# A change to a kernel

A Trainium2 kernel in raw Bass. Each change is traced through the code before it is run; then its result is given, and at the end why.

## The inputs

From the reference program:

~~~python
D_MODEL = 1024
BATCH = 1
SEQ = 512
DEPTH = 1
CONV_WIDTH = D_MODEL // 2
CONV_KERNEL = 31
N_HEADS = 8
HEAD_DIM = 64
ATT_WIDTH = N_HEADS * HEAD_DIM
N_BRANCH = 2
D_FF = -(-8 * D_MODEL // (3 * 256)) * 256
IN_COLS = 2 * CONV_WIDTH + 3 * ATT_WIDTH + N_BRANCH * D_MODEL
Q_BLOCK = 128
EPS = 1e-6
FOX_HEADS = 8
FOX_WIDTH = FOX_HEADS * HEAD_DIM
DIFF_HEADS = 4
DIFF_QK_DIM = 64
DIFF_V_DIM = 2 * DIFF_QK_DIM
DIFF_WIDTH = DIFF_HEADS * DIFF_V_DIM
MIX_WIDTH = FOX_WIDTH + DIFF_WIDTH
D_FF_2 = ((8 * D_MODEL + 767) // 768) * 256
BLOCK_Q = 128
NEG_INF = -1e30
SPLIT_SIZES = (
    FOX_WIDTH,
    FOX_WIDTH,
    FOX_WIDTH,
    FOX_HEADS,
    2 * DIFF_HEADS * DIFF_QK_DIM,
    2 * DIFF_HEADS * DIFF_QK_DIM,
    DIFF_WIDTH,
)
IN_WIDTH = sum(SPLIT_SIZES)
_drawn_inputs = setup_inputs
def setup_inputs(seed=0):
    out = dict(first_inputs(seed))
    for name, value in second_inputs(seed + 1).items():
        if name != "x":
            out[name + "_2"] = value
    return out
def setup_inputs(seed=0):
    import zlib
    import numpy as np
    out = dict(_drawn_inputs(seed))
    spreads = {}
    factors = {'pre_mix_g': 4.247,
     'post_mix_g': 4.002,
     'pre_ffn_g': 4.256,
     'post_ffn_g': 5.415,
     'conv_b': 4.513,
     'conv_ln_g': 7.31,
     'conv_ln_b': 7.859,
     'mix_norm_g_2': 4.346,
     'lambda_q1_2': 200.0,
     'lambda_k1_2': 4.554,
     'lambda_q2_2': 84.72,
     'lambda_k2_2': 23.272,
     'diff_norm_g_2': 24.225,
     'ffn_norm_g_2': 5.349,
     'final_norm_g_2': 23.182}
    for name, (base, spread) in spreads.items():
        noise = np.random.default_rng([zlib.crc32(name.encode()), seed]).standard_normal(out[name].shape)
        drawn = base * np.exp(spread * noise) if base else spread * noise
        out[name] = __import__('jax').numpy.asarray(drawn.astype(out[name].dtype))
    for name, factor in factors.items():
        out[name] = (out[name] * factor).astype(out[name].dtype)
    return out
~~~

## The kernel

This version passes the check below. Parts that the changes do not touch are left out, as marked.

~~~python
from contextlib import ExitStack
import concourse.bass as bass
from concourse import mybir
P = 128
D = 1024
SEQ = 512
KT = D // P
NB = SEQ // P
HEADS = 8
HD = 64
CT = 512 // P
TAPS = 31
PAD = TAPS - 1
FT = 2816 // P
DH = 4
# ... lines 16 to 27 left out
PLAIN = 3
BY_SEVEN = FT - PLAIN
HALF = KT // 2
TOK = SEQ // 2
# ... lines 32 to 83 left out
def build(nc, t):
    f32, f32r, bf16, i32 = mybir.dt.float32, mybir.dt.float32r, mybir.dt.bfloat16, mybir.dt.int32
    ACT, ALU, AX = mybir.ActivationFunctionType, mybir.AluOpType, mybir.AxisListType
    ctx = ExitStack()
    with ctx:
        top = [(nc.sbuf_base + 63) // 64 * 64]
        def place(name, shape, dt, at=None):
            size = 2 if dt == bf16 else 4
            for s in shape[1:]:
                size *= s
            if at is None:
                at = top[0]
                top[0] += (size + 63) // 64 * 64
            assert at + size <= 229376, name
            return nc.alloc_sbuf_tensor_at(name, shape, dt, offset=at)
        K = 1024
# ... lines 100 to 102 left out
        h_at = top[0]
# ... lines 104 to 131 left out
        t_buf = [place(f"t_buf{i}", [P, SEQ], f32) for i in range(2)]
# ... lines 133 to 138 left out
        A0 = top[0]
# ... lines 140 to 160 left out
        h_f = place("h_f", [P, KT, SEQ], f32, at=A0 + 28 * K)
        quads = [place(f"quads{i}", [P, 7 * SEQ], f32, at=A0 + 48 * K + 14 * K * ((i + BY_SEVEN) % 2))
                 for i in range(2)]
        S_AT = {"s1": 76, "s2": 84, "s4": 92}
        s_hi = {n: place(f"{n}_hi", [P, HALF, TOK], f32r, at=A0 + at * K) for n, at in S_AT.items()}
        s_lo = {n: place(f"{n}_lo", [P, HALF, TOK], f32r, at=A0 + (at + 4) * K) for n, at in S_AT.items()}
        s_f = {n: place(f"{n}_f", [P, HALF, TOK], f32, at=A0 + (at + 4) * K) for n, at in S_AT.items()}
        s_f["s3"] = place("s3_f", [P, HALF, TOK], f32, at=A0 + 24 * K)
        s_hi["s3"], s_lo["s3"] = h_hi[:, 0:HALF, TOK:SEQ], h_lo[:, 0:HALF, TOK:SEQ]
        S_ORDER = ("s1", "s2", "s4", "s3")
# ... lines 171 to 182 left out
        pt_hi = place("pt_hi", [P, WIDE], f32r, at=A0 + 80 * K)
        pt_lo = place("pt_lo", [P, WIDE], f32r, at=A0 + 85 * K)
        sel = place("sel", [P, HEADS, P], f32r, at=A0 + 90 * K)
        fc_hl = place("fc_hl", [P, SEQ], f32r, at=A0 + 94 * K)
# ... lines 187 to 195 stand in the diff
        raw_full = [sem(f"raw_full{i}") for i in range(RAW)]
        ada_in = [sem(f"ada_in{k}") for k in range(KT)]
        x_tile = [sem(f"x_tile{k}") for k in range(KT)]
        raw_used, hi_ready, panel_used, ada_dots_done = (sem("raw_used"), sem("hi_ready"), sem("panel_used"),
                                                         sem("ada_dots_done"))
        cols_in, c_in, x_again, lam_in, out_done = (sem("cols_in"), sem("c_in"), sem("x_again"),
                                                          sem("lam_in"), sem("out_done"))
        c_act, consts, consts2, tri_ready, sel_ready = (sem("c_act"), sem("consts"), sem("consts2"),
                                                        sem("tri_ready"), sem("sel_ready"))
# ... lines 205 to 207 left out
        t_ready, th_ready, h_ready, yt_ready, x_ready = (sem("t_ready"), sem("th_ready"), sem("h_ready"),
                                                         sem("yt_ready"), sem("x_ready"))
        x_even = sem("x_even")
# ... lines 211 to 213 left out
        hi_of = {n: sem(f"hi_of_{n}") for n in ("qk1", "v1", "qk2", "v2", "v3", "qk3")}
        lo_of = {n: sem(f"lo_of_{n}") for n in ("qk1", "v1", "qk2", "v2", "v3", "qk3")}
        v_done = {n: sem(f"v_done_{n}") for n in ("v1", "v2", "v3")}
# ... lines 217 to 219 left out
        x_add = {n: sem(f"x_add_{n}") for n in ("wout_a", "wout_b", "ffn_out2")}
        out_done_of = {n: sem(f"out_done_{n}") for n in ("ffn_out1", "ffn_out2", "wout_a", "wout_b")}
        silu_of, prod_of, act_hi_of, act_lo_of = (
            {n: sem(f"{what}_{n}") for n in ("ffn_in1", "ffn_in2")} for what in ("silu", "prod", "act_hi", "act_lo"))
        quad_in = [sem(f"quad_in{i}") for i in range(2)]
        hf_ready, s_made, s_hi_of, s_lo_of, t_made, unit_lo = (sem("hf_ready"), sem("s_made"), sem("s_hi_of"),
# ... lines 226 to 243 left out
        flog_b, flog_ln, fc_ready = sem("flog_b"), sem("flog_ln"), sem("fc_ready")
# ... lines 245 to 252 left out
        QK2_AT = [0, 1, 3, 4, 5, 6, 7, 8]
        K3_AT = [8, 9, 10, 11, 4, 5, 6, 7]
        QK1_BANK = [0, 1, 2, 3, 4, 5, 6, 7]
        V1_BANK = [3, 4, 5, 6]
        GATE_BANK = [7] * 9 + [0, 1, 2, 7, 0, 1, 2]
# ... lines 258 to 264 stand in the diff
        MS_BANK = {1: 7, 2: 5, 3: 6, 4: 0, 5: 1, 6: 6, 7: 0}
        CV_MEAN, CV_VAR = 3, 4
        ROOT_2, ODD_2 = 2, 4
        BY_KEY = [(0, 0, 512), (1, 512, 896), (2, 896, 1280)]
# ... lines 269 to 278 left out
        def out_last(name, m):
            if m % 4 == 3:
                return panel_used, FIRST[name] + (FT * m + FT - 1) // 8 + 1
# ... lines 282 to 286 left out
        def unit_count(s, j, part):
            return 4 * BY_SEVEN * s + UNIT_N[j, part] + 1
# ... lines 289 to 302 left out
        def _(sp):
# ... lines 304 to 311 left out
            def pair_in(s, j):
                if j >= 2:
                    sp.wait_ge(unit_lo, unit_count(s, j - 2, 2))
                elif s == 1:
                    sp.wait_ge(po_done, HEADS + DH)
# ... lines 317 to 340 left out
        def _(pool):
# ... lines 342 to 363 left out
            nc.gpsimd.tensor_scalar(mod_b[:], col("ada_b", KT, KT), 1.0, None, ALU.add).then_inc(mod_one, 1)
            pool.wait_ge(mod_one, 1)
            for k in range(KT):
                pool.wait_ge(ada_dots_done, 2 * k + 2)
                nc.gpsimd.tensor_scalar(gain[:, 0, k:k + 1], mod[:, KT + k:KT + k + 1], mod_b[:, k:k + 1],
                                        col("pre_mix_g", k), ALU.add, ALU.mult).then_inc(mod_ready, 1)
                nc.gpsimd.tensor_scalar(mod[:, k:k + 1], mod[:, k:k + 1], col("ada_b", k), None, ALU.add)\
                    .then_inc(mod_ready, 1)
            for n, (c, j) in enumerate(SUM_ORDER):
                pool.wait_ge(tap_prod, n + 3)
# ... lines 374 to 395 stand in the diff
            for at in (0, HD):
                nc.gpsimd.iota(pos_i[at:at + 1, :], pattern=[[1, SEQ]], base=0, channel_multiplier=0)\
                    .then_inc(consts2, 1)
            pool.wait_ge(consts2, 4)
            for n, off in enumerate((0, 32, 64, 96)):
                nc.gpsimd.affine_select(out=sel_f[:], in_=sel_f[:], compare_op=ALU.not_equal, fill=-1.0, base=-off,
                                        pattern=[[-1, HEADS], [0, P]], channel_multiplier=1).then_inc(consts2, 1)
                pool.wait_ge(consts2, 5 + n)
            nc.gpsimd.tensor_copy(sel[:], sel_f[:]).then_inc(sel_ready, 1)
            nc.gpsimd.tensor_copy(pos_f[:], pos_i[:]).then_inc(sel_ready, 1)
            pool.wait_ge(sel_ready, 2)
            nc.gpsimd.tensor_copy(pos[:], pos_f[:]).then_inc(sel_ready, 1)
# ... lines 408 to 414 stand in the diff
            def link(ins):
                seq[0] += 1
                ins.then_inc(act_seq, 1)
                act.wait_ge(act_seq, seq[0])
            def tables(n):
                nc.scalar.add_instruction(mybir.InstLoadActFuncSet(name=f"I-{nc.next_id()}", act_func_set_id=n))
            def prepare(name, i):
                while prepared[0] <= min(FIRST[name] + i + AHEAD, N_PANELS - 1):
                    p = prepared[0]
                    if p in UNIT:
                        src, w, made = unit_part(p)
                        act.wait_ge(t_made, made)
                    else:
                        src, w = raw[AT[p] % RAW][:], PANEL
                        act.wait_ge(raw_full[AT[p] % RAW], 16 * (AT[p] // RAW + 1))
                    if SLOT_FREE[p]:
                        act.wait_ge(panel_used, SLOT_FREE[p])
                    nc.scalar.activation(w_hi[SLOT[p]][:, 0:w], src, ACT.Copy).then_inc(hi_ready, 1)
                    prepared[0] += 1
# ... lines 434 to 448 left out
            def h_halves(n, shift_of=None, keep=False, between=None):
                for k in range(KT):
# ... lines 451 to 454 left out
                    else:
                        nc.scalar.activation(h_hi[:, k, :], t_buf[k % 2][:], ACT.Copy).then_inc(th_ready, 1)
                    if keep and shift_of:
                        nc.scalar.activation(h_f[:, k, :], t_buf[k % 2][:], ACT.Identity, bias=shift_of(k))\
                            .then_inc(hf_ready, 1)
                    elif keep:
                        nc.scalar.activation(h_f[:, k, :], t_buf[k % 2][:], ACT.Copy).then_inc(hf_ready, 1)
# ... lines 462 to 490 left out
            for c in range(CT):
# ... lines 492 to 494 left out
                nc.scalar.activation(t_buf[c % 2][:], ps[:, 2 * c + 1, :], ACT.Sigmoid).then_inc(glu_sig, 1)
# ... lines 496 to 592 left out
            for m in range(KT):
                prepare("merge", m + 1)
                act.wait_ge(mg_sum, m + 1)
                nc.scalar.activation(h_hi[:, m, :], t_buf[m % 2][:], ACT.Copy).then_inc(mg_hi, 1)
            act.wait_ge(mg_c, KT)
            nc.scalar.dma_start(x[:], t["x"]).then_inc(x_again, 16)
# ... lines 599 to 610 left out
            for k in range(KT):
                act.wait_ge(*(x_ready, k // 2 + 1) if k % 2 else (x_even, k // 2 + 1))
# ... lines 613 to 615 left out
            def ffn_in(s):
                name, seven = ("ffn_in1", "ffn_in2")[s], SEVENS[s]
                pairs0, units0 = BY_SEVEN * s, 4 * BY_SEVEN * s
                def split(i):
                    act.wait_ge(prod_of[name], i + 1)
                    nc.scalar.activation(act_hi[:, i, :], act_f[:, i, :], ACT.Copy).then_inc(act_hi_of[name], 1)
                def sum_hi(n):
                    act.wait_ge(s_made, 4 * s + n + 1)
                    nc.scalar.activation(s_hi[S_ORDER[n]][:], s_f[S_ORDER[n]][:], ACT.Copy).then_inc(s_hi_of, 1)
                for i in range(PLAIN):
# ... lines 626 to 629 left out
                    nc.scalar.activation(t_buf[i % 2][:], ps[:, 2 * i, :], ACT.Silu).then_inc(silu_of[name], 1)
# ... lines 631 to 636 left out
                def copy_out(to, bank):
                    nc.scalar.activation(to, ps[:, bank, 0:TOK], ACT.Copy).then_inc(part_out, 1)
# ... lines 639 to 648 left out
                act.wait_ge(s_made, 4 * s + 4)
                nc.scalar.activation(s_hi["s3"], s_f["s3"][:], ACT.Copy).then_inc(s_hi_of, 1)
                for j in range(BY_SEVEN):
# ... lines 652 to 682 left out
                    nc.scalar.activation(t_buf[j % 2][:, 0:TOK], t_buf[j % 2][:, 0:TOK], ACT.Silu).then_inc(part_silu, 1)
# ... lines 684 to 686 left out
                act.wait_ge(unit_lo, unit_count(s, BY_SEVEN - 1, 3))
# ... lines 688 to 703 left out
            for k in range(KT):
                act.wait_ge(x_ready, KT // 2 + k + 1)
# ... lines 706 to 708 left out
                if k == 3:
                    prepare("qk2", UNSCALED - 1 - AHEAD)
            prepare("qk2", UNSCALED - AHEAD)
            root(5)
            h_halves(2, between=lambda k: prepare("qk2", UNSCALED + 1 - AHEAD) if k == 0 else None)
            def u_tile(n):
                act.wait_ge(t_ready, 3 * KT + n + 1)
                nc.scalar.activation(m_hi[:, QK[n], :], u_out[n % 2][:], ACT.Copy).then_inc(hi_of["qk2"], 1)
            def flog_parts():
                act.wait_ge(flog_b, 2)
                link(nc.scalar.activation(t_buf[0][:], fc_f[:], ACT.Abs))
                prepare("qk2", UNSCALED + 1)
                link(nc.scalar.activation(t_buf[0][:], t_buf[0][:], ACT.Exp, scale=-1.0))
                nc.scalar.activation(t_buf[0][:], t_buf[0][:], ACT.Ln, bias=1.0).then_inc(flog_ln, 1)
            prepare("qk2", UNSCALED)
# ... lines 724 to 730 stand in the diff
                    j = QK2_AT.index(i)
                    qk_tile("qk2", i, QK2_BANK[i], QK[j], j % 2, m_hi)
            act.wait_ge(lam_dot, 2)
            nc.scalar.activation(lam_s[:, 2:4], lam_s[:, 0:2], ACT.Exp).then_inc(lam_exp, 1)
# ... lines 735 to 760 left out
            v_tiles("v2", v2_hi, V2_BANK)
# ... lines 762 to 783 left out
            def square_head(h):
                act.wait_ge(dn_clamp, h + 1)
                nc.scalar.activation(sq[h % 2][:], t_buf[h % 2][:], ACT.Square).then_inc(dn_sq, 1)
# ... lines 787 to 814 left out
            for m in range(KT):
                if m % 2 == 0:
                    prepare("wout_b", m // 2)
                act.wait_ge(x_add["wout_b"], m + 1)
# ... lines 819 to 830 left out
        def _(dve):
# ... lines 832 to 836 left out
            def feed(name, i, dots=False):
                last = min(FIRST[name] + i + AHEAD, N_PANELS - 1)
                upto = ORDER_AT[last + 1] - 1 if dots else ORDER_AT[last]
                while taken[0] <= upto:
                    kind, q = ORDER[taken[0]]
                    what, j = ITEMS[q] if kind == "item" else (kind, 0)
                    if what == "unit":
                        src, w, _ = unit_part(q)
                        dve.wait_ge(hi_ready, q + 1)
                        nc.vector.tensor_tensor(w_lo[SLOT[q]][:, 0:w], src, w_hi[SLOT[q]][:, 0:w].bitcast(f32),
                                                ALU.subtract).then_inc(unit_lo, 1)
                    elif what == "ada":
                        dve.wait_ge(raw_full[q % RAW], 16 * (q // RAW + 1))
                        nc.vector.scalar_tensor_tensor(out=raw[q % RAW][:], in0=raw[q % RAW][:], scalar=1.0,
                                                       in1=c_all[:], op0=ALU.mult, op1=ALU.mult,
                                                       accum_out=mod[:, j:j + 1]).then_inc(raw_used, 1)
                    else:
                        p = FIRST[what] + j
                        dve.wait_ge(hi_ready, p + 1)
                        nc.vector.tensor_tensor(w_lo[SLOT[p]][:], raw[q % RAW][:], w_hi[SLOT[p]][:].bitcast(f32),
                                                ALU.subtract).then_inc(raw_used, 1)
                    taken[0] += 1
            def first_sums(s, j):
                n = 4 * BY_SEVEN * s + 4 * j
                dve.wait_ge(quad_in[j % 2], 32 * (s * ((BY_SEVEN + 1 - j % 2) // 2) + j // 2 + 1))
                nc.vector.tensor_tensor(quad(j, 1), quad(j, 5), quad(j, 2), ALU.subtract).then_inc(t_made, 1)
                dve.wait_ge(t_made, n + 1)
                nc.vector.tensor_tensor(quad(j, 4), quad(j, 6), quad(j, 1), ALU.subtract).then_inc(t_made, 1)
            def second_sums(s, j):
                n = 4 * BY_SEVEN * s + 4 * j
                nc.vector.tensor_tensor(quad(j, 5), quad(j, 6), quad(j, 5), ALU.subtract).then_inc(t_made, 1)
                dve.wait_ge(t_made, n + 2)
                nc.vector.tensor_tensor(quad(j, 0), quad(j, 3), quad(j, 4), ALU.subtract).then_inc(t_made, 1)
            def normalise(n, n_root, gain_of, shift_of=None, kept=None, between=None):
                def lo(k):
                    dve.wait_ge(th_ready, H_AT[n] + k + 1)
                    if shift_of:
                        nc.vector.scalar_tensor_tensor(out=h_lo[:, k, :], in0=t_buf[k % 2][:], scalar=shift_of(k),
                                                       in1=h_hi[:, k, :].bitcast(f32), op0=ALU.add,
                                                       op1=ALU.subtract).then_inc(h_ready, 1)
                    else:
                        nc.vector.tensor_tensor(h_lo[:, k, :], t_buf[k % 2][:], h_hi[:, k, :].bitcast(f32),
                                                ALU.subtract).then_inc(h_ready, 1)
                dve.wait_ge(rstd_ready, n_root)
                for k in range(KT):
                    if k >= 2:
                        dve.wait_ge(h_ready, H_AT[n] + k - 1)
                    if k >= 2 and kept is not None:
                        dve.wait_ge(hf_ready, KT * kept + k - 1)
# ... lines 886 to 892 left out
            def add_unscaled():
                def add(k):
                    dve.wait_ge(yt_ready, KT + k + 1)
                    nc.vector.tensor_tensor(x[:, k, :], x[:, k, :], t_buf[k % 2][:], ALU.add).then_inc(x_ready, 1)
                def scaled(k):
                    if k >= 2:
                        dve.wait_ge(x_ready, KT // 2 + k - 1)
                    nc.vector.scalar_tensor_tensor(out=t_buf[k % 2][:], in0=y_ffn[:, k, :], scalar=gain[:, 3, k:k + 1],
                                                   in1=rstd[:], op0=ALU.mult, op1=ALU.mult).then_inc(yt_ready, 1)
# ... lines 902 to 918 left out
            def add_normed_2():
                def scaled(k):
                    if k >= 4 and k % 2 == 0:
                        dve.wait_ge(x_even, k // 2 - 1)
                    if k >= 3 and k % 2:
                        dve.wait_ge(x_ready, k // 2)
                    nc.vector.scalar_tensor_tensor(out=ps[:, ODD_2, :] if k % 2 else t_buf[k // 2 % 2][:],
                                                   in0=y_mix[:, k, :], scalar=gain[:, 1, k:k + 1],
                                                   in1=ps[:, ROOT_2, :], op0=ALU.mult, op1=ALU.mult)\
                        .then_inc(yt_ready, 1)
# ... lines 929 to 931 left out
                for k in range(1, KT, 2):
                    if k + 1 < KT:
                        scaled(k + 1)
                    dve.wait_ge(yt_ready, k + 1)
                    nc.vector.tensor_tensor(x[:, k, :], x[:, k, :], ps[:, ODD_2, :], ALU.add).then_inc(x_ready, 1)
                    if k + 2 < KT:
                        scaled(k + 2)
            def add_square(n, opens=False):
# ... lines 940 to 944 left out
                else:
                    nc.vector.tensor_tensor(acc[:], acc[:], sq[n % 2][:], ALU.add).then_inc(sq_used, 1)
# ... lines 947 to 959 left out
            def qk_lo_tile(name, i, bank, to, j, hi, lo, n):
                dve.wait_ge(hi_of[name], n)
                nc.vector.scalar_tensor_tensor(out=lo[:, to, :], in0=ps[:, bank, :], scalar=qk_scale[:, j:j + 1],
                                               in1=hi[:, to, :].bitcast(f32), op0=ALU.mult, op1=ALU.subtract)\
                    .then_inc(lo_of[name], 1)
            def v_tiles(name, hi, lo, banks):
                for tt in range(NB):
                    dve.wait_ge(hi_of[name], tt + 1)
                    nc.vector.tensor_tensor(lo[:, tt, :], ps[:, banks[tt], :], hi[:, tt, :].bitcast(f32),
                                            ALU.subtract).then_inc(lo_of[name], 1)
# ... lines 970 to 981 left out
            def first_lo(k):
                dve.wait_ge(th_ready, k + 1)
                nc.vector.scalar_tensor_tensor(out=h_lo[:, k, :], in0=t_buf[k % 2][:], scalar=mod[:, k:k + 1],
                                               in1=h_hi[:, k, :].bitcast(f32), op0=ALU.add,
                                               op1=ALU.subtract).then_inc(h_ready, 1)
# ... lines 987 to 1011 left out
            def softplus(h):
                zb = 3 * (h % 2)
                dve.wait_ge(z_exp, h + 1)
                for c, lo, up in BY_KEY:
                    nc.vector.scalar_tensor_tensor(out=sb_e[:, lo:up], in0=ps[:, zb + c, 0:up - lo], scalar=0.0,
                                                   in1=sb_e[:, lo:up], op0=ALU.max, op1=ALU.add).then_inc(sp_part, 1)
# ... lines 1018 to 1021 left out
                nc.vector.tensor_tensor(sb_lo[:], sb_e[:], sb_hi[:].bitcast(f32), ALU.subtract).then_inc(sp_ready, 1)
            def head_lo(h, hi, lo, ready, out):
                rows = slice(HD * (h % 2), HD * (h % 2) + HD)
                dve.wait_ge(ready, h + 1)
                nc.vector.tensor_tensor(lo[rows, h // 2, :], ps[rows, 6, :], hi[rows, h // 2, :].bitcast(f32),
                                        ALU.subtract).then_inc(out, 1)
# ... lines 1028 to 1035 left out
            for h in range(HEADS):
# ... lines 1037 to 1042 left out
                nc.vector.tensor_tensor(a_lo[:], sb_a[:], a_hi[:].bitcast(f32), ALU.subtract).then_inc(a_ready, 1)
# ... lines 1044 to 1047 left out
            for i in range(KT + 1, 2 * KT):
# ... lines 1049 to 1051 left out
                if i == 11:
                    dve.wait_ge(cv_mean, 1)
                    for c in range(CT):
                        nc.vector.scalar_tensor_tensor(out=conv[:, c, :], in0=ps[:, CV_MEAN, :],
                                                       scalar=-float(D // 512), in1=conv[:, c, :], op0=ALU.mult,
                                                       op1=ALU.add).then_inc(cv_sub, 1)
                if i == 13:
# ... lines 1059 to 1063 left out
                    for c in range(CT):
                        dve.wait_ge(cv_hi_s, c + 1)
                        nc.vector.tensor_tensor(cv_lo[:, c, :], conv[:, c, :], cv_hi[:, c, :].bitcast(f32),
                                                ALU.subtract).then_inc(cv_ready, 1)
            dve.wait_ge(gate_sig, 2)
            def merge_lo(m):
                dve.wait_ge(mg_hi, m + 1)
                nc.vector.tensor_tensor(h_lo[:, m, :], t_buf[m % 2][:], h_hi[:, m, :].bitcast(f32), ALU.subtract)\
                    .then_inc(mg_lo, 1)
            feed("merge", 0)
            for m in range(KT):
# ... lines 1075 to 1080 left out
                nc.vector.tensor_tensor(t_buf[m % 2][:], ps[:, bank_c, :], gate_c[:, m, :], ALU.mult)\
# ... lines 1082 to 1084 left out
                nc.vector.tensor_tensor(t_buf[m % 2][:], t_buf[m % 2][:], sq[m % 2][:], ALU.add).then_inc(mg_sum, 1)
                if m < KT - 1:
                    feed("merge", m + 1)
                merge_lo(m)
            feed("wo", 0, dots=True)
            link(nc.vector.memset(acc[:], 0.0))
# ... lines 1091 to 1099 stand in the diff
            link(nc.vector.scalar_tensor_tensor(out=gain[:, 2, :], in0=mod[:, 32:40], scalar=1.0,
                                                in1=col("pre_ffn_g", 0, KT), op0=ALU.add, op1=ALU.mult))
            dve.wait_ge(y_out["wo"], KT)
            dve.wait_ge(x_again, 16)
            add_normed_2()
            normalise(1, 3, lambda k: gain[:, 2, k:k + 1], lambda k: mod[:, 24 + k:25 + k], kept=0)
            def ffn_in(s):
                name, seven = ("ffn_in1", "ffn_in2")[s], SEVENS[s]
                pairs0 = BY_SEVEN * s
                up = acc
                def split_lo(i):
                    dve.wait_ge(act_hi_of[name], i + 1)
                    nc.vector.tensor_tensor(act_lo[:, i, :], act_f[:, i, :], act_hi[:, i, :].bitcast(f32),
                                            ALU.subtract).then_inc(act_lo_of[name], 1)
                def sum_lo(n):
                    dve.wait_ge(s_made, 4 * s + min(n + 2, 4))
                    dve.wait_ge(s_hi_of, 4 * s + n + 1)
# ... lines 1117 to 1124 stand in the diff
                    dve.wait_ge(panel_used, FIRST[name] + 2 * i + 2)
                    dve.wait_ge(silu_of[name], i + 1)
                    nc.vector.tensor_tensor(act_f[:, i, :], ps[:, 2 * i + 1, :], t_buf[i % 2][:], ALU.mult)\
                        .then_inc(prod_of[name], 1)
# ... lines 1129 to 1133 left out
                def second_tokens(j):
                    dve.wait_ge(part_out, 4 * (pairs0 + j) + U3_OUT)
                    nc.vector.tensor_tensor(up[:, TOK:SEQ], sq[1][:, 0:TOK], sq[1][:, TOK:SEQ], ALU.add)\
                        .then_inc(part_sum, 1)
                def product(j):
                    dve.wait_ge(part_silu, 2 * (pairs0 + j) + SILU_C21)
                    dve.wait_ge(part_sum, 3 * (pairs0 + j) + C22)
                    nc.vector.tensor_tensor(act_f[:, PLAIN + j, :], up[:], t_buf[j % 2][:], ALU.mult)\
                        .then_inc(prod_of[name], 1)
                dve.wait_ge(s_hi_of, 4 * s + 4)
                nc.vector.tensor_tensor(s_lo["s3"], s_f["s3"][:], s_hi["s3"].bitcast(f32), ALU.subtract)\
                    .then_inc(s_lo_of, 1)
# ... lines 1146 to 1152 stand in the diff
                    if more:
                        first_sums(s, j + 1)
                    if j:
                        feed(seven, UNIT_N[j - 1, 3])
                    if more:
                        second_sums(s, j + 1)
# ... lines 1159 to 1166 left out
                    dve.wait_ge(prod_of[name], PLAIN + max(j - 1, 0))
                    nc.vector.tensor_tensor(t_buf[j % 2][:, 0:TOK], ps[:, bank_c, 0:TOK], sq[0][:, 0:TOK], ALU.add)\
# ... lines 1169 to 1172 left out
                    dve.wait_ge(prod_of[name], PLAIN + j)
                    nc.vector.tensor_tensor(up[:, 0:TOK], ps[:, bank_b, 0:TOK], sq[0][:, TOK:SEQ], ALU.add)\
# ... lines 1175 to 1179 left out
                second_tokens(BY_SEVEN - 1)
# ... lines 1181 to 1183 left out
                product(BY_SEVEN - 1)
                dve.wait_ge(prod_of[name], FT)
                link(nc.vector.memset(acc[:], 0.0))
                feed(out, 2 - AHEAD)
                for n in range(11, FT):
                    split_lo(n)
            ffn_in(0)
            for m in range(KT):
                for i in range(22 * m // 8, 22 * (m + 1) // 8):
                    feed("ffn_out1", i)
                if m == KT - 1:
                    feed("qk2", UNSCALED - 2 - AHEAD)
                add_square(3 * KT + m)
            dve.wait_ge(raw_used, AT[FIRST["ffn_out1"] + 11])
            link(nc.vector.tensor_tensor(mod[:, 40:48], mod[:, 40:48], col("ada_b", 40, KT), ALU.add))
            link(nc.vector.tensor_tensor(gain[:, 3, :], mod[:, 40:48], col("post_ffn_g", 0, KT), ALU.mult))
# ... lines 1200 to 1205 stand in the diff
                dve.wait_ge(panel_used, FIRST["qk2"] + 3)
                nc.vector.tensor_tensor(sq[1][:], ps[:, QK2_BANK[2], :], rstd[:], ALU.mult).then_inc(flog_b, 1)
                dve.wait_ge(flog_b, 1)
                nc.vector.tensor_scalar(fc_f[:], sq[1][:], col("b_forget_2"), None, ALU.add).then_inc(flog_b, 1)
                dve.wait_ge(flog_b, 2)
                link(nc.vector.tensor_scalar(t_buf[1][:], fc_f[:], 0.0, None, ALU.min))
                feed("qk2", UNSCALED + 1)
# ... lines 1213 to 1215 left out
                link(nc.vector.tensor_tensor_scan(acc[:], t_buf[1][:], t_buf[0][:], 0.0, ALU.add, ALU.subtract))
                link(nc.vector.tensor_copy(fc_hl[0:32, :], acc[0:32, :]))
                link(nc.vector.tensor_tensor(sq[0][0:32, :], acc[0:32, :], fc_hl[0:32, :].bitcast(f32), ALU.subtract))
# ... lines 1219 to 1221 left out
            def u_tile(n):
                i = U_TILES[n]
                dve.wait_ge(panel_used, FIRST["qk2"] + UNSCALED)
                if n >= 2:
                    dve.wait_ge(lo_of["qk2"], QK2_OUT.index(U_TILES[n - 2]) + 1)
                nc.vector.scalar_tensor_tensor(out=u_out[n % 2][:], in0=ps[:, QK2_BANK[i], :],
                                               scalar=qk_scale[:, n % 2:n % 2 + 1], in1=rstd[:], op0=ALU.mult,
                                               op1=ALU.mult).then_inc(t_ready, 1)
            def u_tile_lo(n):
                dve.wait_ge(hi_of["qk2"], QK2_OUT.index(U_TILES[n]) + 1)
                nc.vector.tensor_tensor(m_lo[:, QK[n], :], u_out[n % 2][:], m_hi[:, QK[n], :].bitcast(f32),
                                        ALU.subtract).then_inc(lo_of["qk2"], 1)
            feed("qk2", UNSCALED)
            flog_sums()
            u_tile_lo(0)
# ... lines 1237 to 1243 stand in the diff
                elif n >= 2:
                    j = QK2_AT.index(i)
                    qk_lo_tile("qk2", i, QK2_BANK[i], QK[j], j % 2, m_hi, m_lo, n + 1)
            dve.wait_ge(lam_in, 16)
# ... lines 1248 to 1252 left out
            link(nc.vector.tensor_tensor(lam_s[:, 4:5], lam_s[:, 3:4], lam_s[:, 2:3], ALU.subtract))
            link(nc.vector.tensor_scalar(lam_s[:, 5:6], lam_s[:, 4:5], -LAM_INIT, None, ALU.add))
# ... lines 1255 to 1306 left out
            v_tiles("v2", v2_hi, v2_lo, V2_BANK)
# ... lines 1308 to 1336 left out
            def mean_head(h):
# ... lines 1338 to 1343 left out
                nc.vector.scalar_tensor_tensor(out=rstd[:], in0=mean, scalar=EPS, in1=down[:],
                                               op0=ALU.add, op1=ALU.mult).then_inc(dn_eps, 1)
# ... lines 1346 to 1349 left out
            def lo_head(h):
                dve.wait_ge(dn_hi, h + 1)
                nc.vector.scalar_tensor_tensor(out=m_lo[:, 8 + h, :], in0=o_diff[:, h, :], scalar=lam_s[:, 6:7],
                                               in1=m_hi[:, 8 + h, :].bitcast(f32), op0=ALU.mult,
                                               op1=ALU.subtract).then_inc(dn_ready, 1)
            def fox_part(m):
                dve.wait_ge(*half_last("wout_a", m))
                nc.vector.tensor_tensor(x[:, m, :], x[:, m, :], ps[:, 7, :], ALU.add).then_inc(x_add["wout_a"], 1)
# ... lines 1358 to 1364 left out
            for h in range(DH):
# ... lines 1366 to 1373 left out
                if h + 1 < DH:
# ... lines 1375 to 1381 left out
                    lo_head(h - 1)
            mean_head(DH - 1)
            normalise_head(DH - 1)
            lo_head(DH - 1)
# ... lines 1386 to 1403 stand in the diff
            for m in range(KT):
                for i in range(22 * m // 8, 22 * (m + 1) // 8):
                    feed("ffn_out2", i)
                dve.wait_ge(*out_last("ffn_out2", m))
                nc.vector.tensor_tensor(x[:, m, :], x[:, m, :], ps[:, OUT_BANK[m], :], ALU.add)\
# ... lines 1409 to 1415 left out
        def _(pe):
# ... lines 1417 to 1548 left out
            def stick_out(n):
# ... lines 1550 to 1552 left out
                else:
                    pe.wait_ge(lo_of["v1"], NB)
                cols_ = slice(P * (n // 2), P * (n // 2) + P)
                weighted_v(lambda kb: (v_hi[:, kb, cols_], v_lo[:, kb, cols_]), (a_hi, a_lo), pv_done)
            def gate(i):
                if 0 < i <= KT:
                    pe.wait_ge(gate_out, i)
                elif i == 0:
                    pe.wait_ge(lo_of["qk1"], 8)
# ... lines 1562 to 1566 left out
            pe.wait_ge(lo_of["qk1"], 3)
# ... lines 1568 to 1571 left out
            pe.wait_ge(lo_of["v1"], 3)
# ... lines 1573 to 1625 left out
            pe.wait_ge(yt_ready, 1)
# ... lines 1627 to 1629 left out
            def ffn_in(s, n):
# ... lines 1631 to 1637 left out
                def a11(k):
                    return h_hi[:, k, first], h_lo[:, k, first]
                def a12(k):
                    return h_hi[:, HALF + k, first], h_lo[:, HALF + k, first]
                def a22(k):
                    return h_hi[:, HALF + k, second], h_lo[:, HALF + k, second]
                def s3(k):
# ... lines 1645 to 1656 left out
                def last_product(j):
                    u = unit(j, 3)
                    pe.wait_ge(part_out, 4 * (pairs0 + j) + U3_OUT)
                    part(ps[:, banks_of(j)[0], first], u, 0, a22, False).then_inc(panel_used, 1)
                pe.wait_ge(prod_of[name], 2)
                for j in range(BY_SEVEN):
# ... lines 1663 to 1667 left out
                    part(ps[:, bank_a, first], u, 1, a11).then_inc(part_done, 1)
                    if j == 0:
                        pe.wait_ge(s_lo_of, sums0 + 1)
                    part(ps[:, bank_b, first], u, 0, sums("s1")).then_inc(panel_used, 1)
# ... lines 1672 to 1677 left out
                    part(ps[:, bank_a, first], u, 1, sums("s2"), False).then_inc(part_done, 1)
                    if j:
                        pe.wait_ge(part_sum, 3 * (n - 1) + C11)
                    part(ps[:, bank_c, first], u, 0, a12).then_inc(panel_used, 1)
# ... lines 1682 to 1685 left out
                    part(ps[:, bank_b, first], u, 1, sums("s4"), False).then_inc(part_done, 1)
                    pe.wait_ge(part_out, 4 * n + U2_OUT)
                    part(ps[:, bank_a, first], u, 0, s3, False).then_inc(panel_used, 1)
                last_product(BY_SEVEN - 1)
            def ffn_out(name, ins_name):
                for m in range(KT):
                    for k in range(FT):
# ... lines 1693 to 1697 left out
                        if k == 0:
                            pe.wait_ge(prod_of[ins_name], PLAIN if m < 2 else FT)
                        ins = mul(ps[:, OUT_BANK[m], :], panel(name, i, P * part),
                                  (act_hi[:, k, :], act_lo[:, k, :]), k == 0, k == FT - 1)
                        if part == 7:
                            ins.then_inc(panel_used, 1)
                        elif k == FT - 1:
                            ins.then_inc(out_done_of[name], 1)
            ffn_in(0, H_AT[1])
            ffn_out("ffn_out1", "ffn_in1")
# ... lines 1708 to 1712 left out
            pe.wait_ge(yt_ready, KT + 1)
            busy(2, 4)
            pe.wait_ge(x_ready, KT // 2 + 1)
# ... lines 1716 to 1718 left out
            many_tiles("qk2", range(UNSCALED - 1), QK2_BANK, lambda k: u_hi[:, k, :], lambda k: u_lo[k][:], U_AT)
            sum_over_features(5)
            tile("qk2", UNSCALED - 1, QK2_BANK[UNSCALED - 1], u)
            two_tiles("qk2", UNSCALED, UNSCALED + 1, QK2_BANK[UNSCALED:UNSCALED + 2], h,
# ... lines 1723 to 1729 stand in the diff
                for qb in range(NB):
                    bank, at = Q_BANK[qb]
                    if n and qb != 1:
                        pe.wait_ge(s_exp, NB * (n - 1) + max(qb + 1, 2))
# ... lines 1734 to 1744 left out
            def transpose_map(n, buf):
# ... lines 1746 to 1748 left out
                else:
                    pe.wait_ge(lo_of["v3"], NB)
# ... lines 1751 to 1759 left out
            def diff_scores(n):
                i = (n - HEADS) // 2
                pe.wait_ge(lo_of["qk3"], 5 + i)
# ... lines 1763 to 1769 left out
            def qk3(i):
                pe.wait_ge(lo_of["qk3"], i) if i else pe.wait_ge(lo_of["v3"], 2)
                tile("qk3", i, 7, h)
            pe.wait_ge(lo_of["qk2"], 5)
            pe.wait_ge(fc_ready, 3)
            pe.wait_ge(sel_ready, 3 + DH)
# ... lines 1776 to 1803 left out
            def fox_part(m):
                if m % 2 == 0:
                    halves_ready("wout_a", m // 2)
                pe.wait_ge(x_add["wout_a"], m) if m else pe.wait_ge(lo_of["qk3"], 8)
# ... lines 1808 to 1832 left out
            def wout_part(m, k):
                ins = mul(ps[:, WOUT_BANK[m], :], panel("wout_b", m // 2, P * (CT * (m % 2) + k)),
                          (m_hi[:, 8 + k, :], m_lo[:, 8 + k, :]), k == 0, k == CT - 1)
                if k == CT - 1:
                    ins.then_inc(panel_used if m % 2 else out_done_of["wout_b"], 1)
# ... lines 1838 to 1844 left out
            for m in range(4, KT):
                halves_ready("wout_b", m // 2)
                if m == 7:
                    pe.wait_ge(x_add["wout_b"], 1)
# ... lines 1849 to 1897 left out
        "qk2": np.insert(by_tile(w2[:, 0:1024])[qk_order], 2, by_tile(flog), axis=0),
# ... lines 1899 to 1902 left out
        "wout_b": by_tile(g["w_out_2"][0][512:]),
# ... lines 1904 to 1907 left out
    feed, t = {}, {}
# ... lines 1909 to 1917 left out
~~~

## The check

Each version is built for the chip and then run in the instruction-level simulator with its race detector on. The run must end, and the outputs must be finite and agree with the reference within bounds. A version can fail by a data race, a semaphore race, a deadlock, NaN or inf, wrong values, a read of memory that it has not written, or a refusal by the build. The simulator fills memory that was never written with NaN and refuses most reads of bytes that still belong to an earlier tile.

## Change 1, to the kernel above

~~~diff
--- before.py
+++ after.py
@@ -187,9 +187,9 @@
         pos = place("pos", [P, SEQ], f32r, at=A0 + 96 * K)
         slope = place("slope", [P, DH, P], f32r, at=A0 + 98 * K)
         fc_f = place("fc_f", [P, SEQ], f32, at=A0 + 64 * K)
-        sel_f = place("sel_f", [P, HEADS, P], f32, at=A0 + 66 * K)
-        pos_f = place("pos_f", [P, SEQ], f32, at=A0 + 70 * K)
-        pos_i = place("pos_i", [P, SEQ], i32, at=A0 + 72 * K)
+        sel_f = place("sel_f", [P, HEADS, P], f32, at=h_at + 16 * K)
+        pos_f = place("pos_f", [P, SEQ], f32, at=h_at + 20 * K)
+        pos_i = place("pos_i", [P, SEQ], i32, at=h_at + 22 * K)
         ps = ctx.enter_context(nc.psum_tensor("ps", [P, 8, SEQ], f32))
         def sem(name):
             return ctx.enter_context(nc.semaphore(name))
@@ -258,7 +258,7 @@
         MERGE_BANK = [(5, 6), (1, 2)]
         WO_BANK = [3, 4, 7, 0]
         OUT_BANK = [4, 5, 6, 7, 0, 1, 2, 3]
-        QK2_BANK = [3, 4, 5, 6, 7, 0, 1, 2, 3]
+        QK2_BANK = [3, 4, 5, 6, 7, 0, 1, 2, 5]
         V2_BANK = [7, 3, 4, 5]
         V3_BANK = [6, 7, 3, 4]
         WOUT_BANK = [0, 1, 2, 3, 4, 5, 7, 0]
@@ -374,22 +374,11 @@
                 if n >= 2:
                     pool.wait_ge(pool_tap, n - 1)
                 nc.gpsimd.tensor_tensor(conv[:, c, :], conv[:, c, :], tap_buf[n % 3][:], ALU.add).then_inc(pool_tap, 1)
-            def by_seven(s):
-                a11, a12 = h_f[:, 0:HALF, 0:TOK], h_f[:, HALF:KT, 0:TOK]
-                a21, a22 = h_f[:, 0:HALF, TOK:SEQ], h_f[:, HALF:KT, TOK:SEQ]
-                pool.wait_ge(hf_ready, KT * (s + 1))
-                nc.gpsimd.tensor_tensor(s_f["s1"][:], a21, a22, ALU.add).then_inc(s_made, 1)
-                pool.wait_ge(s_made, 4 * s + 1)
-                nc.gpsimd.tensor_tensor(s_f["s2"][:], s_f["s1"][:], a11, ALU.subtract).then_inc(s_made, 1)
-                pool.wait_ge(s_made, 4 * s + 2)
-                nc.gpsimd.tensor_tensor(s_f["s4"][:], a12, s_f["s2"][:], ALU.subtract).then_inc(s_made, 1)
-                nc.gpsimd.tensor_tensor(s_f["s3"][:], a11, a21, ALU.subtract).then_inc(s_made, 1)
             pool.wait_ge(x_again, 16)
             for k in range(0, KT, 2):
                 pool.wait_ge(yt_ready, k + 1)
                 nc.gpsimd.tensor_tensor(x[:, k, :], x[:, k, :], t_buf[k // 2 % 2][:], ALU.add).then_inc(x_even, 1)
-            by_seven(0)
-            pool.wait_ge(x_ready, KT // 2 + KT)
+            pool.wait_ge(prod_of["ffn_in1"], FT)
             nc.gpsimd.memset(sel_f[:], 0.0).then_inc(consts2, 1)
             nc.gpsimd.memset(pos_i[:], 0).then_inc(consts2, 1)
             pool.wait_ge(consts2, 2)
@@ -408,7 +397,6 @@
             for h in range(DH):
                 nc.gpsimd.tensor_scalar(slope[:, h, :], ones_d[:], D * 2.0 ** (-8.0 * (h + 1) / DH), None,
                                         ALU.mult).then_inc(sel_ready, 1)
-            by_seven(1)
         @block.scalar
         def _(act):
             seq, prepared = [0], [0]
@@ -724,7 +712,7 @@
             flog_parts()
             for n, i in enumerate(QK2_OUT):
                 if n == 4:
-                    prepare("v2", 0)
+                    prepare("v2", -1)
                 if i in U_TILES:
                     u_tile(U_TILES.index(i))
                 else:
@@ -1091,9 +1079,9 @@
             for m in range(KT):
                 feed("wo", m, dots=m < 3)
                 add_square(KT + m)
-                if m in (4, 5):
-                    first_sums(0, m - 4)
-                    second_sums(0, m - 4)
+                if m == 4:
+                    first_sums(0, 0)
+                    second_sums(0, 0)
             dve.wait_ge(raw_used, AT[FIRST["ffn_in1"]])
             link(nc.vector.tensor_tensor(mod[:, 16:40], mod[:, 16:40], col("ada_b", 16, 24), ALU.add))
             link(nc.vector.tensor_tensor(gain[:, 1, :], mod[:, 16:24], col("post_mix_g", 0, KT), ALU.mult))
@@ -1117,8 +1105,25 @@
                     which = S_ORDER[n]
                     nc.vector.tensor_tensor(s_lo[which][:], s_f[which][:], s_hi[which][:].bitcast(f32),
                                             ALU.subtract).then_inc(s_lo_of, 1)
+                def first_token_sums():
+                    a11 = h_f[:, 0:HALF, 0:TOK]
+                    a21, a22 = h_f[:, 0:HALF, TOK:SEQ], h_f[:, HALF:KT, TOK:SEQ]
+                    dve.wait_ge(hf_ready, KT * (s + 1))
+                    nc.vector.tensor_tensor(s_f["s1"][:], a21, a22, ALU.add).then_inc(s_made, 1)
+                    dve.wait_ge(s_made, 4 * s + 1)
+                    nc.vector.tensor_tensor(s_f["s2"][:], s_f["s1"][:], a11, ALU.subtract).then_inc(s_made, 1)
+                def second_token_sums():
+                    a11, a12 = h_f[:, 0:HALF, 0:TOK], h_f[:, HALF:KT, 0:TOK]
+                    a21 = h_f[:, 0:HALF, TOK:SEQ]
+                    dve.wait_ge(s_made, 4 * s + 2)
+                    nc.vector.tensor_tensor(s_f["s4"][:], a12, s_f["s2"][:], ALU.subtract).then_inc(s_made, 1)
+                    nc.vector.tensor_tensor(s_f["s3"][:], a11, a21, ALU.subtract).then_inc(s_made, 1)
                 for i in range(PLAIN):
                     feed(name, 2 * i)
+                    if i == 0:
+                        first_token_sums()
+                        feed(name, 1)
+                        second_token_sums()
                     if i == 1:
                         sum_lo(2)
                     feed(name, 2 * i + 1)
@@ -1146,7 +1151,7 @@
                 for j in range(BY_SEVEN):
                     n, (bank_a, bank_b, bank_c) = pairs0 + j, banks_of(j)
                     last = j == BY_SEVEN - 1
-                    more = 0 < j < BY_SEVEN - 1
+                    more = j < BY_SEVEN - 1
                     feed(seven, UNIT_N[j, 0])
                     if j:
                         second_tokens(j - 1)
@@ -1200,6 +1205,7 @@
             dve.wait_ge(y_out["ffn_out1"], KT)
             add_unscaled()
             feed("qk2", UNSCALED - AHEAD)
+            dve.wait_ge(sel_ready, 3 + DH)
             normalise(2, 5, lambda k: col("mix_norm_g_2", k),
                       between=lambda k: feed("qk2", UNSCALED + 1 - AHEAD) if k == 0 else None)
             def flog_sums():
@@ -1237,7 +1243,7 @@
             u_tile_lo(1)
             for n, i in enumerate(QK2_OUT):
                 if n == 4:
-                    feed("v2", 0)
+                    feed("v2", -1)
                 if n >= 2 and i in U_TILES:
                     u_tile(U_TILES.index(i))
                     u_tile_lo(U_TILES.index(i))
@@ -1386,18 +1392,20 @@
             link(nc.vector.memset(acc[:], 0.0))
             dve.wait_ge(x_add["wout_a"], KT)
             def wout_step(m):
-                if m % 2 == 0:
-                    feed("wout_b", m // 2)
+                if m == 0:
+                    feed("wout_b", 0)
                 dve.wait_ge(*half_last("wout_b", m))
                 nc.vector.tensor_tensor(x[:, m, :], x[:, m, :], ps[:, WOUT_BANK[m], :], ALU.add)\
                     .then_inc(x_add["wout_b"], 1)
+                if m and m % 2 == 0:
+                    feed("wout_b", m // 2)
             wout_step(0)
             for m in range(1, KT):
                 wout_step(m)
                 add_square(5 * KT + m - 1)
-                if m in (3, 4):
-                    first_sums(1, m - 3)
-                    second_sums(1, m - 3)
+                if m == 3:
+                    first_sums(1, 0)
+                    second_sums(1, 0)
             add_square(6 * KT - 1)
             normalise(3, 6, lambda k: col("ffn_norm_g_2", k), kept=1)
             ffn_in(1)
@@ -1723,7 +1731,7 @@
                       lambda k: (h_ready, H_AT[2] + k + 1))
             for i in range(UNSCALED + 2, 9):
                 if i == 8:
-                    pe.wait_ge(lo_of["qk2"], 1)
+                    pe.wait_ge(flog_b, 1)
                 tile("qk2", i, QK2_BANK[i], h)
             def softmax_scores(n, q_tile, k_tile, row_term):
                 rows = rows_of(n)
~~~

### Trace

1. The hunks, in order.
 - `sel_f`, `pos_f` and `pos_i` move from A0+66K..74K to `h_at`+16K..24K.
 - `QK2_BANK[8]` goes from 3 to 5.
 - Pool loses `by_seven`. Its constant block now waits `prod_of["ffn_in1"]` >= FT instead of `x_ready` >= 12.
 - Scalar: `prepare("v2", 0)` becomes -1.
 - Vector after wo: only pair 0 has its weight sums made there.
 - Vector `ffn_in`: the four token sums are added, writing `s_f` and incrementing `s_made`.
 - `more` is now true at j = 0.
 - A wait `sel_ready` >= 3+DH precedes `normalise(2, ...)`.
 - `feed("v2", 0)` becomes -1.
 - `wout_step`: later feeds follow the addition, and only pair 0 is made there.
 - PE tile 8 waits `flog_b` >= 1 instead of `lo_of["qk2"]` >= 1.

2. New addresses. `sel_f` is 8·128·4 = 4 KiB, at 16K..20K. `pos_f` takes 20K..22K and `pos_i` 22K..24K. A [P, 8, 512] half of h is 16 KiB, so if `h_hi` starts at `h_at` and `h_lo` follows (placements left out), these cover `h_lo` k = 0..3. Could PE still read `h_lo` when Pool writes? Pool waits for 22 products. `product(18)` waits for C21's silu and C22's sum. Units 0 to 3 feed the four token/weight blocks, and the final a22 product is needed for its output before the last activation. PE's reads of `h_lo`, including the s3 half, therefore precede product 22. The semaphore chain PE, Scalar or Vector, Pool closes it.

3. The other end: `normalise(2)` rewrites `h_lo`. `sel_ready` receives 1 for `sel`, 1 for `pos_f`, 1 for `pos`, and 4 for `slope`, which is 7 = 3+DH. The copy of `sel_f` and both uses of `pos_i`/`pos_f` are among those seven. Each of the seven increments is counted, so reaching 7 needs all of them. Vector cannot overwrite a source early. Pool needs only products made before this point, so the new wait closes no cycle.

4. Pool's targets are now written earlier, during ffn_out1: `sel` 90K..94K, `pos` 96K..98K, `slope` 98K..100K. These overlap `s2_lo` (88K..92K), `s4_hi` (92K..96K) and `s4_lo` (96K..100K). Their last PE readers are units 1 and 2 of j = 18, before product 22. Whether `y_ffn` or the act halves reach 90K stands in left-out lines. The printed code shows no such overlap.

5. `x_ready` >= 12 also went away for Pool. The block reads no x, and Pool's own x additions come earlier on `x_even`. Nothing else printed depended on it.

6. `s_made` counts for s = 0. s1 gives 1; Vector waits 1; s2 gives 2; Vector waits 2; s4 and s3 give 4. For s = 1 they are 5, 6, 6, 8. All increments now come from Vector, whose queue is strict FIFO by the Trainium skill's TensorE page. The explicit waits cover the same-engine dependencies s1 to s2 and s2 to s4. s3 reads only `h_f`. `sum_lo(2)` waits 4, already issued. `hf_ready` >= 8(s+1) matches `kept` 0 and 1.

7. Does `feed(name, 1)` between the sums deadlock? It waits on Scalar's weight copies. Scalar's `sum_hi(0)` needs 1 and `sum_hi(1)` needs 2, both already issued. A `sum_hi(2)` ahead of the needed prepare would block. Its place is left out; Vector's own `sum_lo(2)` comes at i = 1, which suggests no such order.

8. Two SBUF inputs now go to Vector over all 128 partitions, from the same start quadrant, fp32. They are legal and no cross-quadrant case arises.

9. Pair 1's weight sums are now made inside j = 0, after `feed(seven, UNIT_N[0, 0])`. Could that feed look ahead to unit (1,0), which needs `first_sums(s, 1)`? The feed order is (0,0), (0,1), (0,2), (1,0), so (1,0) is at index 3. The feed reaches index AHEAD, so AHEAD = 3 would hang. AHEAD's line is left out. `feed(out, 2 - AHEAD)` extends to output panel 2. `feed("qk2", UNSCALED - 2 - AHEAD)` has the same form. AHEAD = 2 fits, reaching (0,2), whose t comes from pair 0.

10. Pair sequence. Old: j = 0, 1 early, then 2..18 from j = 1..17. New: 0 early, then 1..18 from j = 0..17. `t_made` still rises 4 per pair: pair 1 waits n+1 = 5 and n+2 = 6. Its `quad_in[1]` value at s = 0 is 32; at s = 1 it is 32·(9+1) = 320, after nine odd pairs. `pair_in` for j = 1 does not wait on Vector's unit work. Scalar's next prepare may wait for pair 1, and Vector reaches it without Scalar.

11. Bank 5 for tile 8. Bank 5 held tile 2, the forget-gate tile. Its only printed reader is the Vector multiply into `sq[1]`, whose increment is `flog_b` = 1. PE waits for exactly that. The second increment follows a Vector wait on the first, so no alternative increment meets the wait. Up to `flog_b` = 1, `flog_sums` needs only tile 2 and feeds, so no cycle through tile 8 appears.

12. Later users of bank 5. `V2_BANK` = [7, 3, 4, 5]. Formerly v2 tile 1 in bank 3 had to follow tile 8's release; tile 3 comes later on PE, so the same release would cover bank 5. The actual waits and the fox `Q_BANK` are left out; scores in bank 5 before tile 8 is read would be a fault, but no printed line shows it.

13. `v2` -1. Both engines drop one panel of lookahead. With AHEAD = 2 they reach v2 panel 1, so panels 0 and 1 are available, and later calls catch up through their `while` loops.

14. `wout_step`. Step 0 feeds 0, reaching panel 2. Steps 2 and 3 need panel 1, step 4 needs panel 2. The feed after step 2 reaches panel 3, needed at steps 6 and 7. Scalar's `prepare("wout_b", 3)` precedes `x_add` 7 and requires only freed slots and loaded raw data. No cycle forms.

15. Weighing. No certain fault appears. The riskiest access is Pool's write of `sel_f` over `h_lo`, closed by `prod_of` >= 22 before and `sel_ready` >= 7 after. Remaining doubts are AHEAD, the v2 and score waits around bank 5, and what lies at 90K..100K during ffn_out1. The forecast is that the version passes.

Verdict before the run: it passes the check (chance of passing: 76 in 100).

### Result

The version passed the check.

## Why change 1 passed

A near version deadlocked:

~~~text
DeadlockException: Deadlock detected!
simulate(): machine quiescent with 54 timeline(s) still parked — deadlock:
  core 0 I-1566: parked on SemWait { wait: SyncWait { sync_type: semaphore, id: 145, ant_name: Some("x_even"), wait_mode: sem_ge_imm, wait_value: Some(1), wait_reg: None }, receive_overhead_ns: 4 }
  core 0 I-360: parked on SemWait { wait: SyncWait { sync_type: semaphore, id: 119, ant_name: Some("raw_used"), wait_mode: sem_ge_imm, wait_value: Some(79), wait_reg: None }, receive_overhead_ns: 0 }
[cut]
~~~

From that version to this one:

~~~diff
--- before.py
+++ after.py
@@ -375,4 +375,8 @@
                     pool.wait_ge(pool_tap, n - 1)
                 nc.gpsimd.tensor_tensor(conv[:, c, :], conv[:, c, :], tap_buf[n % 3][:], ALU.add).then_inc(pool_tap, 1)
+            pool.wait_ge(x_again, 16)
+            for k in range(0, KT, 2):
+                pool.wait_ge(yt_ready, k + 1)
+                nc.gpsimd.tensor_tensor(x[:, k, :], x[:, k, :], t_buf[k // 2 % 2][:], ALU.add).then_inc(x_even, 1)
             pool.wait_ge(prod_of["ffn_in1"], FT)
             nc.gpsimd.memset(sel_f[:], 0.0).then_inc(consts2, 1)
~~~

The change removes `def by_seven(s):` and `by_seven(0)` on either side of Pool's even-row residual loop. That loop is where the edit could most easily have broken the kernel, because it holds the only printed increments of `x_even`. It survives: `nc.gpsimd.tensor_tensor(x[:, k, :], x[:, k, :], t_buf[k // 2 % 2][:], ALU.add).then_inc(x_even, 1)` runs for k = 0, 2, 4, 6 and brings the count to 4. Scalar needs 1 to 4 through `(x_even, k // 2 + 1)` on even k. Vector's `scaled(k)` needs 1 at k = 4 and 2 at k = 6.

The near version lacks exactly this loop and its `x_again` wait. Its message shows `x_even` parked at value 1. Both Scalar at k = 0 and Vector at k = 4 use that value, and the message does not name the engine. The park on `raw_used` at 79 is likely downstream: a stalled Vector stops its feeds.

The rule comes from the code and the message: a wait whose increments were deleted never ends.

The moved token sums hold too. Vector makes s1, s2, s4 and s3 itself, and it waits for the earlier result before s2 and before s4. The `sel_f` overlay is bounded by `prod_of["ffn_in1"]` >= 22 before it and `sel_ready` >= 7 after it.

On a chip. No chip run of this version is shown, and a pass in the simulator leaves that open.

The trace in hindsight. The forecast was right. Steps 2, 3, 6 and 11 carry most of it. The near version's risk is met only by a clause in step 5, "Pool's own x additions come earlier on `x_even`"; it does not count them against their waiters (4 increments, highest wait 4). Step 6 is false in "For s = 1 they are 5, 6, 6, 8": in the order it lists for s = 0 the values are 5, 5, 6, 6, 8. Step 10 is false in "Vector reaches it without Scalar": before it makes pair 1, Vector waits `s_hi_of` >= 4s + 4, and its feed of unit (0, 0) waits on `hi_ready`, and Scalar makes both increments. What matters is that those Scalar copies do not themselves need pair 1, which for the feed is step 9's question. Steps 2, 4, 7, 9 and 12 rest on left-out lines, and steps 13 and 14 on step 9's guess AHEAD = 2. The pass settles, for the simulated run, the doubts about AHEAD, bank 5 and the 90K..100K range; it does not show the value of AHEAD.

To carry over. When a helper that stood around a loop is moved to another engine, check that the loop between its definition and its call remains, and count the loop's increments against every wait on that semaphore on the other engines.
